# A change to a kernel

A Trainium2 kernel in Tile for eight cores. Each change is traced through the code before it is run; then its result is given, and at the end why.

## The inputs

From the reference program:

~~~python
D_MODEL = 1024
BATCH = 1
SEQ = 2048
DEPTH = 1
CHUNK = 64
QBLOCK = 128
EPS = 1e-6
NEG_INF = -1e30
DA_HEADS = 4
DA_QK_DIM = 64
DA_V_DIM = 128
DA_WIDTH = DA_HEADS * DA_V_DIM
GDN_HEADS = 4
GDN_K_DIM = 128
GDN_V_DIM = 128
GDN_WIDTH = GDN_HEADS * GDN_V_DIM
CONV_K = 4
GDN_CONV_DIM = 2 * GDN_HEADS * GDN_K_DIM + GDN_HEADS * GDN_V_DIM
N_BRANCH = 2
N_GROUPS = 4
EXPERTS_PER_GROUP = 8
N_EXPERTS = N_GROUPS * EXPERTS_PER_GROUP
TOP_K = 2
D_EXPERT = 512
MOE_BLOCK = 128
IN_SPLITS = [DA_HEADS * 2 * DA_QK_DIM, DA_HEADS * 2 * DA_QK_DIM, DA_HEADS * DA_V_DIM,
             GDN_HEADS * GDN_K_DIM, GDN_HEADS * GDN_K_DIM, GDN_HEADS * GDN_V_DIM, GDN_HEADS * GDN_V_DIM,
             GDN_HEADS, GDN_HEADS, N_BRANCH * D_MODEL]
D_IN = sum(IN_SPLITS)
kernel_name = 'hybrid_diffattn_gdn_hmoe_adaln'
~~~

The reference program's inputs, by name, type and shape, before any split over the cores:

~~~text
x: bfloat16 [1, 2048, 1024]
c: bfloat16 [1, 1024]
w_ada: bfloat16 [1, 1024, 6144]
b_ada: bfloat16 [1, 6144]
norm1_gain: bfloat16 [1, 1024]
w_in: bfloat16 [1, 1024, 5640]
da_q_norm: bfloat16 [1, 64]
da_k_norm: bfloat16 [1, 64]
da_lambda_q1: bfloat16 [1, 64]
da_lambda_k1: bfloat16 [1, 64]
da_lambda_q2: bfloat16 [1, 64]
da_lambda_k2: bfloat16 [1, 64]
da_out_norm: bfloat16 [1, 128]
gdn_conv: bfloat16 [1, 4, 1536]
gdn_a_log: bfloat16 [1, 4]
gdn_dt_bias: bfloat16 [1, 4]
gdn_out_norm: bfloat16 [1, 128]
w_branch_a: bfloat16 [1, 512, 1024]
w_branch_b: bfloat16 [1, 512, 1024]
w_out: bfloat16 [1, 1024, 1024]
norm2_gain: bfloat16 [1, 1024]
w_group: bfloat16 [1, 1024, 4]
b_group: bfloat16 [1, 4]
w_router: bfloat16 [1, 1024, 32]
b_router: bfloat16 [1, 32]
w1: bfloat16 [1, 32, 1024, 512]
w3: bfloat16 [1, 32, 1024, 512]
w2: bfloat16 [1, 32, 512, 1024]
~~~

## The kernel

This version passes the check below. Parts that the changes do not touch are left out, as marked.

~~~python
import math
import numpy as np
import ml_dtypes
import concourse.bass as bass
from concourse import mybir
from concourse.kernels.custom_comms import mesh
F = mybir.dt.float32
H = mybir.dt.float16
FR = mybir.dt.float32r
B = mybir.dt.bfloat16
I32 = mybir.dt.int32
U32 = mybir.dt.uint32
ACT = mybir.ActivationFunctionType
OP = mybir.AluOpType
AX = mybir.AxisListType
G8 = [list(range(8))]
EPS = 1e-6
def input_shard_spec():
    c8 = ("core_a", "core_b", "hbm")
    return {"w_ada": (None, None, c8), "b_ada": (None, c8)}
def _consts():
    i = np.arange(128)
# ... lines 23 to 55 left out
    for r in range(8):
        misc[r, :, 0] = 0.0 if r == 0 else 1.0
        for j in range(4):
            misc[r, :, 1 + j] = r + 8 * j
# ... lines 60 to 63 left out
def kernel(tc, ins, outs):
    nc = tc.nc
    dbg = {o.name: o for o in outs[1:]}
    V, S, T, P = nc.vector, nc.scalar, nc.tensor, nc.gpsimd
# ... lines 68 to 78 left out
    with es:
        pc = es.enter_context(tc.sbuf_pool(name="pc", bufs=1))
        ps = es.enter_context(tc.psum_pool(name="ps", bufs=1))
        def psum(shape, dt=F, tag="mm", name="pst"):
            return ps.tile(shape, dt, tag=tag, bufs={"mm": 3, "tp": 2, "at": 3}[tag], name=name)
        rows = pc.tile([96, 128], B, name="rows")
# ... lines 85 to 90 left out
        csb = pc.tile([128, 1280], B, name="csb")
        nc.sync.dma_start(csb[:, 0:128], d_cb[:, 0:128])
        wada = pm.tile([128, 8, 768], B, name="wada")
# ... lines 94 to 96 left out
        xo = pc.tile([128, 2, 1024], B, name="xo")
        xh = pm.tile([8, 1024], B, name="xh")
# ... lines 99 to 102 left out
        misc = pc.tile([128, 8], F, name="misc")
        nc.sync.dma_start(misc[:], d_misc[bass.ds(pid, 1), :, :].rearrange("o p f -> p (o f)"))
        cst = pc.tile([128, 642], F, name="cst")
# ... lines 106 to 111 left out
        ident_ = pc.tile([128, 128], F, name="ident_")
        V.tensor_copy(ident_[:], csb[:, 0:128])
        ident = ident_[:]
        identb = csb[:, 0:128]
        identr = pc.tile([128, 128], FR, name="identr")
        V.tensor_copy(identr[:], identb)
        identh = pc.tile([128, 128], H, name="identh")
        V.tensor_copy(identh[:], identb)
        ones2r = pc.tile([128, 2], FR, name="ones2r")
        V.memset(ones2r[:].bitcast(F), 1.0)
        half2r = pc.tile([128, 2], FR, name="half2r")
        V.memset(half2r[:].bitcast(F), 0.0)
        V.memset(half2r[0:64, 0:1].bitcast(F), 1.0)
        V.memset(half2r[64:128, 1:2].bitcast(F), 1.0)
        negh = pc.tile([128, 1], F, name="negh")
        V.memset(negh[:], -0.5)
        def rsq(dst, src, eps):
            V.tensor_scalar(dst, src, eps, None, OP.add)
            P.tensor_tensor(dst, dst, negh[0:dst.shape[0], :].to_broadcast(list(dst.shape)), OP.pow)
        cols = pc.tile([128, 96], F, name="cols")
        pcol = psum([128, 96], B, tag="tp")
        T.transpose(pcol[:, 0:22], rows[0:22, :], identb[0:22, 0:22])
        V.tensor_copy(cols[:, 0:22], pcol[:, 0:22])
        pcol = psum([128, 96], B, tag="tp")
        T.transpose(pcol[:], rows[:], identb[0:96, 0:96])
        V.tensor_copy(cols[:, 22:96], pcol[:, 22:96])
        conv_c = lambda t, j: cols[:, 30 + t * 12 + j:31 + t * 12 + j]
        V.tensor_scalar(cols[:, 78:79], cols[:, 78:79], 0.8, None, OP.mult)
        V.tensor_scalar(cols[:, 79:80], cols[:, 79:80], 0.5, None, OP.mult)
        V.tensor_scalar(cols[64:128, 80:81], cols[64:128, 80:81], 8.0, None, OP.mult)
        modc = pc.tile([128, 48], F, name="modc")
        th = pm.tile([128, 8], F, name="th")
        S.activation(th[:], cols[:, 0:8], ACT.Tanh, scale=0.5)
        sc = pm.tile([128, 8], F, name="sc")
        V.scalar_tensor_tensor(sc[:], th[:], 1.0, cols[:, 0:8], OP.add, OP.mult)
        V.tensor_scalar(sc[:], sc[:], 0.5, None, OP.mult)
        s2 = pm.tile([128, 8, 2], B, name="s2")
# ... lines 149 to 154 left out
        m6 = pm.tile([128, 6], F, name="m6")
        m12 = pm.tile([128, 12], F, name="m12")
        V.tensor_copy(m12[:], pmod[:])
        mv = m12[:].rearrange("p (j t) -> p j t", t=2)
        V.tensor_tensor(m6[:], mv[:, :, 0], mv[:, :, 1], OP.add)
        V.tensor_tensor(m6[:], m6[:], cols[:, 8:14], OP.add)
        m8 = pc.tile([128, 8, 6], F, name="m8")
        mesh.tile_mesh_allgather_device(tc, m8[:], m6[:], "R P F -> S P R F", replica_groups=G8)
        V.tensor_copy(modc[:], m8[:].rearrange("p r j -> p (r j)"))
        dta = pc.tile([128, 2], B, name="dta")
        lt = pc.tile([128, 4, 64], B, name="lt")
        A1 = pc.tile([128, 8], F, name="A1")
        V.scalar_tensor_tensor(A1[:], modc[:, 8:16], 1.0, cols[:, 14:22], OP.add, OP.mult)
        V.tensor_scalar(A1[:], A1[:], 32.0, None, OP.mult)
        A2 = pc.tile([128, 8], F, name="A2")
        es_r = ExitStack()
        recv = es_r.enter_context(tc.sbuf_pool(name="recv", bufs=1))
        RA = recv.tile([97, 8, 512], FR, name="RA")
        RV = recv.tile([128, 8, 260], H, name="RV")
        RB = recv.tile([128, 8, 512], H, name="RB")
        RG = recv.tile([128, 8, 4], F, name="RG")
        zt = pc.tile([128, 2, 512], H, name="zt")
        gt = pc.tile([128, 2, 2048], H, name="gt")
        es_w = ExitStack()
        pw = es_w.enter_context(tc.sbuf_pool(name="pw", bufs=1))
        hT = pw.tile([128, 8, 2, 132], H, name="hT")
        def xnorm(dst, src, n):
            junk = pm.tile([128, 1024], F, tag="junk", bufs=1, name="junk")
            ss = pm.tile([128, 1], F, tag="ss", bufs=3, name="ss")
            S.activation(junk[0:n, :], src, ACT.Square, accum_out=ss[0:n, :])
            rsq(ss[0:n, :], ss[0:n, :], 1024 * EPS)
            S.activation(dst, src, ACT.Copy, scale=ss[0:n, 0:1])
        xn = pm.tile([128, 2, 1024], F, name="xn")
        xhn = pm.tile([8, 1024], F, name="xhn")
        for t in range(2):
            xnorm(xn[:, t, :], xo[:, t, :], 128)
        xnorm(xhn[:], xh[:], 8)
        pth = psum([128, 8, 8], tag="at")
        for k in range(8):
            T.transpose(pth[:, k, :], xhn[:, k * 128:(k + 1) * 128], ident[0:8, 0:8])
        for k2 in range(4):
# ... lines 196 to 200 left out
            for dk in range(2):
                k = 2 * k2 + dk
                if dk:
                    V.tensor_scalar(hT[:, k, :, 4:132], pt[:, dk, :, :], A1[:, k:k + 1], modc[:, k:k + 1], OP.mult, OP.add)
                else:
                    S.activation(hT[:, k, :, 4:132], pt[:, dk, :, :], ACT.Identity, scale=A1[:, k:k + 1], bias=modc[:, k:k + 1])
        for k in range(8):
# ... lines 208 to 214 left out
        recvC = pC.tile([128, 8, 384], H, name="recvC")
        wa = pC.tile([128, 4, 1024], B, name="wa")
        wbb = pC.tile([128, 4, 1024], B, name="wbb")
        wo = pC.tile([128, 8, 1024], B, name="wo")
        es_s = ExitStack()
        psnd = es_s.enter_context(tc.sbuf_pool(name="psnd", bufs=1, side="right"))
        def load_cols(c0, n=512, hold=None):
            wf = pw.tile([128, 8, 512], B, tag="wf", bufs=5, name="wf")
            for hh in range(2):
                if hold is not None:
                    V.tensor_copy(wf[0:1, hh * 4, 0:2], hold)
                nc.sync.dma_start(wf[:, hh * 4:hh * 4 + 4, 0:n], w_in[hh * 512:(hh + 1) * 512, c0:c0 + n].rearrange("(k p) f -> p k f", p=128))
            return wf
        def tokmm(wf, n, t):
            pq = psum([128, 512], tag="mm")
            for k in range(8):
                T.matmul(pq[:, 0:n], hT[:, k, t, 4:132], wf[:, k, 0:n], start=(k == 0), stop=(k == 7))
            return pq
        def gates_z(c, wf):
            for t in range(2):
                pq = tokmm(wf, 512, t)
                tt = pw.tile([128, 512], F, tag="tz", bufs=2, name="tz")
                S.activation(tt[:], pq[:], ACT.Tanh, scale=0.5)
                if c == 4:
                    V.scalar_tensor_tensor(zt[:, t, :], tt[:], 1.0, pq[:], OP.add, OP.mult)
                else:
                    V.tensor_scalar(gt[:, t, c * 512:(c + 1) * 512], tt[:], 0.5, 0.5, OP.mult, OP.add)
        gcol = lambda c: 3072 if c == 4 else 3592 + c * 512
        sendB = psnd.tile([128, 8, 512], H, tag="send", name="sendB")
        sendG = psnd.tile([128, 8, 4], F, name="sendG")
        gv = sendG[:].rearrange("p (h t) e -> p t h e", t=2)
        for sec in range(3):
            wf = load_cols(1536 + sec * 512, hold=m8[0:1, 7, 0:2] if sec else None)
            if sec == 0:
                V.tensor_copy(cst[0:1, 0:2], m8[0:1, 7, 0:2])
                V.tensor_copy(csb[0:1, 128:130], m8[0:1, 7, 0:2])
            wg = load_cols(gcol((4, 0, 1)[sec]), hold=m8[0:1, 7, 0:2] if sec == 0 else None)
            if sec == 0:
                nc.sync.dma_start(cst[:], d_cf[:, :])
                nc.sync.dma_start(csb[:, 128:1280], d_cb[:, 128:1280])
            if sec < 2:
                psc = psum([128, 4, 2, 2], tag="tp")
            for hd in range(4):
                j = sec * 4 + hd
                pq = psum([128, 2, 132], tag="mm")
                for k in range(8):
                    T.matmul(pq[:], wf[:, k, hd * 128:(hd + 1) * 128], hT[:, k, :, :], start=(k == 0), stop=(k == 7))
                y = pw.tile([128, 2, 128], F, tag="y", bufs=3, name="y")
# ... lines 263 to 265 left out
                tt = pw.tile([128, 2, 128], F, tag="tt", bufs=3, name="tt")
                S.activation(tt[:], y[:], ACT.Tanh, scale=0.5)
                if sec < 2:
                    dst = sendB[:, 2 * hd:2 * hd + 2, sec * 128:sec * 128 + 128]
                    V.scalar_tensor_tensor(dst, tt[:], 1.0, y[:], OP.add, OP.mult)
                    sq = pw.tile([128, 2, 128], FR, tag="sq", bufs=2, name="sq")
                    P.tensor_tensor(sq[:], dst, dst, OP.mult)
                    for t in range(2):
                        T.matmul(psc[:, hd, t, :], sq[:, t, :], ones2r[:], start=True, stop=True)
                    src, c0 = [sendB[:, 2 * hd + t, 128:256] for t in range(2)], 256
                else:
                    sv = pw.tile([128, 2, 128], H, tag="sv", bufs=2, name="sv")
                    V.scalar_tensor_tensor(sv[:], tt[:], 1.0, y[:], OP.add, OP.mult)
                    src, c0 = [sv[:, t, :] for t in range(2)], 384
                if sec:
                    pt = psum([128, 2, 128], H, tag="at")
                    for t in range(2):
                        T.transpose(pt[:, t, :], src[t], identh[:])
                    S.mul(sendB[:, 2 * hd:2 * hd + 2, c0:c0 + 128], pt[:], 1.0 if sec == 1 else 0.5)
                if hd == 1:
                    gates_z((4, 0, 1)[sec], wg)
            if sec < 2:
                for t in range(2):
                    V.tensor_copy(gv[:, t, :, 2 + sec], psc[:, :, t, 0])
        wf = load_cols(3584, 8)
        for t in range(2):
            pq = tokmm(wf, 8, t)
            V.tensor_copy(gv[:, t, :, 0:2], pq[:, 0:8].rearrange("p (e h) -> p h e", e=2))
        mesh.tile_mesh_alltoall_device(tc, RG[:], sendG[:], replica_groups=G8)
        mesh.tile_mesh_alltoall_device(tc, RB[:], sendB[:], replica_groups=G8)
        sendV = psnd.tile([128, 8, 260], H, name="sendV")
        sv4 = sendV[:].rearrange("p s (t d) -> p s t d", d=130)
        V.memset(sv4[:, :, :, 128:129], 1.0)
        V.memset(sv4[:, :, :, 129:130], 0.0)
        wf = load_cols(1024)
        for t in range(2):
            pq = tokmm(wf, 512, t)
            src = pq[:].rearrange("p (h d) -> p h d", d=128)
            dst = sv4[:, :, t, 0:128].rearrange("p (h m) d -> p h m d", m=2)
            V.tensor_copy(dst[:, :, 0, :], src)
            S.copy(dst[:, :, 1, :], src)
        mesh.tile_mesh_alltoall_device(tc, RV[:], sendV[:], replica_groups=G8)
        sendQ = psnd.tile([64, 8, 512], FR, tag="send", name="sendQ")
        wqk = [load_cols(0), load_cols(512)]
        wfs = pw.tile([128, 8, 8, 2, 64], B, name="wfs")
        for qk in range(2):
            for hh in range(2):
                src_ = wqk[qk][:, hh * 4:hh * 4 + 4, :].rearrange("p k (s d) -> p k s d", d=64)
                V.tensor_copy(wfs[:, hh * 4:hh * 4 + 4, :, qk, :], src_) if qk == 0 else S.copy(wfs[:, hh * 4:hh * 4 + 4, :, qk, :], src_)
        for g in range(2):
            raw4 = pw.tile([128, 4, 256], F, tag="si4", bufs=2, name="raw4")
            psc = psum([128, 4, 2, 2], tag="tp")
            for s in range(4):
                pq = psum([128, 2, 128], tag="mm")
                for k in range(8):
                    T.matmul(pq[:], wfs[:, k, g * 4 + s, :, :].rearrange("p e d -> p (e d)"), hT[:, k, :, 4:132], start=(k == 0), stop=(k == 7))
                pqf = pq[:].rearrange("p t f -> p (t f)")
                V.tensor_copy(raw4[:, s, :], pqf)
                sq = pw.tile([128, 256], FR, tag="sq", bufs=2, name="sq")
                S.activation(sq[:], pqf, ACT.Square)
                for t in range(2):
                    T.matmul(psc[:, s, t, :], sq[:, t * 128:(t + 1) * 128], half2r[:], start=True, stop=True)
            rq = pw.tile([128, 16], F, tag="rq", bufs=2, name="rq")
            rsq(rq[:], psc[:].rearrange("p s t e -> p (s t e)"), 64 * EPS)
            rqr = pw.tile([128, 16, 64], FR, tag="rqr2", bufs=1, name="rqr2")
            P.tensor_copy(rqr[:], rq[:].unsqueeze(2).to_broadcast([128, 16, 64]))
            for s in range(4):
                pr_ = psum([128, 2, 128], tag="at")
                for t in range(2):
                    T.matmul(pr_[:, t, :], rqr[:, (s * 2 + t) * 2:(s * 2 + t) * 2 + 2, :].rearrange("p e d -> p (e d)"), identr[:], start=True, stop=True)
                prf = pr_[:].rearrange("p t f -> p (t f)")
                V.scalar_tensor_tensor(sendQ[:, g * 4 + s, 0:256], raw4[0:64, s, :], cols[0:64, 80:81], prf[0:64, :], OP.mult, OP.mult)
                V.scalar_tensor_tensor(sendQ[:, g * 4 + s, 256:512], raw4[64:128, s, :], cols[64:128, 80:81], prf[64:128, :], OP.mult, OP.mult)
        mesh.tile_mesh_alltoall_device(tc, RA[0:64, :, :], sendQ[:], replica_groups=G8)
        V.memset(RA[64:96, :, :].bitcast(F), 0.0)
        V.memset(RA[96:97, :, 256:512].bitcast(F), 1.0)
        nc.sync.dma_start(dta[:, 0:1], ins["gdn_dt_bias"][0, bass.ds(pid // 2, 1)].partition_broadcast(128))
        nc.sync.dma_start(dta[:, 1:2], ins["gdn_a_log"][0, bass.ds(pid // 2, 1)].partition_broadcast(128))
        for n, nm in enumerate(("da_lambda_q1", "da_lambda_k1", "da_lambda_q2", "da_lambda_k2")):
            nc.sync.dma_start(lt[:, n, :], ins[nm][0, :].partition_broadcast(128))
        am = recv.tile([128, 256], B, name="am")
        nc.sync.dma_start(am[:], d_cm[bass.ds(pid, 1), :, :].rearrange("o p f -> p (o f)"))
        nc.sync.dma_start(RA[64:65, :, :].rearrange("p r f -> p (r f)").bitcast(F), d_sl[bass.ds(pid, 1), :, :].rearrange("o p f -> p (o f)"))
# ... lines 349 to 352 left out
        for wt_, nm_, kk in ((wa, "w_branch_a", 4), (wbb, "w_branch_b", 4), (wo, "w_out", 8)):
            S.copy(wt_[0:1, 0, 0:2], hold)
            nc.sync.dma_start(wt_[:], ins[nm_][0].rearrange("(k p) f -> p k f", p=128))
        d_y = [nc.dram_tensor("d_y%d" % c, [2048, 512], B) for c in range(2)]
        d_yr = [nc.dram_tensor("d_yr%d" % c, [2048, 512], B) for c in range(2)]
        zr = pc.tile([128, 512], B, name="zr")
        V.memset(zr[:], 0.0)
        S.mul(zr[0:1, 0:2], hold, 0.0)
        for c in range(2):
            for hh in range(2):
                nc.sync.dma_start(d_y[c][hh * 1024:(hh + 1) * 1024, :].rearrange("(c p) f -> p c f", p=128), zr[:].unsqueeze(1).to_broadcast([128, 8, 512]))
        nlam = pc.tile([128, 1], F, name="nlam")
        with tc.sbuf_pool(name="plam", bufs=1) as pl:
            pr = pl.tile([128, 2, 64], F, name="pr")
            V.tensor_tensor(pr[:], lt[:, 0::2, :], lt[:, 1::2, :], OP.mult)
            sm = pl.tile([128, 2], F, name="sm")
            V.tensor_reduce(sm[:], pr[:], AX.X, OP.add)
            ex = pl.tile([128, 2], F, name="ex")
# ... lines 371 to 373 left out
        if "d_RA" in dbg:
            nc.sync.dma_start(dbg["d_RA"][:, :, :], RA[0:64].bitcast(F))
            nc.sync.dma_start(dbg["d_RV"][:, :, :], RV[:])
            nc.sync.dma_start(dbg["d_RB"][:, :, :], RB[:])
            nc.sync.dma_start(dbg["d_RG"][:, :, :], RG[:])
            nc.sync.dma_start(dbg["d_z"][:, :, :], zt[:])
        if "stop1" in dbg:
            return
        g2b = pc.tile([128, 1024], F, name="g2b")
        g1b = pC.tile([128, 1024], F, name="g1b")
        wr = pC.tile([128, 8, 36], B, name="wr")
        S.copy(wr[0:1, 0, 0:2], hold)
        S.copy(wr[0:1, 0, 32:34], hold)
        nc.sync.dma_start(wr[:, :, 0:32], ins["w_router"][0].rearrange("(k p) f -> p k f", p=128))
        nc.sync.dma_start(wr[:, :, 32:36], ins["w_group"][0].rearrange("(k p) f -> p k f", p=128))
        rb = pC.tile([128, 36], B, name="rb")
        nc.sync.dma_start(rb[:, 0:32], ins["b_router"][0, :].partition_broadcast(128))
        nc.sync.dma_start(rb[:, 32:36], ins["b_group"][0, :].partition_broadcast(128))
        wrf = pC.tile([128, 8, 36], F, name="wrf")
        rbf = pC.tile([128, 36], F, name="rbf")
        def prepare():
            for dst, c0 in ((g1b, 16), (g2b, 40)):
                for hh in range(2):
                    pb = psum([128, 512], tag="tp")
                    for k in range(4):
                        T.matmul(pb[:, k * 128:(k + 1) * 128], modc[:, c0 + hh * 4 + k:c0 + hh * 4 + k + 1].to_broadcast([128, 128]), ident, start=True, stop=True)
                    S.copy(dst[:, hh * 512:(hh + 1) * 512], pb[:])
            P.tensor_copy(wrf[:], wr[:])
            pb = psum([128, 36], tag="tp")
            for k in range(8):
                T.matmul(pb[:], modc[:, 24 + k:25 + k].to_broadcast([128, 128]), wrf[:, k, :], start=(k == 0), stop=(k == 7))
            V.tensor_tensor(rbf[:], pb[:], rb[:], OP.add)
            for k in range(8):
                P.tensor_scalar(wrf[:, k, :], wrf[:, k, :], A2[:, k:k + 1], None, OP.mult)
        sendC = psnd.tile([128, 8, 384], H, tag="send", name="sendC")
# ... lines 409 to 412 left out
        onesf = pg.tile([128, 128], F, name="onesf")
        V.memset(onesf[:], 1.0)
        onesh = pg.tile([128, 128], H, name="onesh")
        V.memset(onesh[:], 1.0)
        dtf = pg.tile([128, 2], F, name="dtf")
# ... lines 418 to 420 left out
        zb = pg.tile([128, 2, 8], F, name="zb")
        V.tensor_scalar(zb[:, 0, :], RG[:, :, 1], dtf[:, 0:1], None, OP.add)
        V.tensor_scalar(zb[:, 1, :], RG[:, :, 0], -1.0, None, OP.mult)
        ab = pg.tile([128, 2, 8], F, name="ab")
        S.activation(ab[:], zb[:], ACT.Abs)
        ln4 = pg.tile([128, 4, 8], F, name="ln4")
        S.activation(ln4[:, 0:2, :], ab[:], ACT.Exp, scale=-1.0)
        V.tensor_scalar(ln4[:, 0:2, :], ln4[:, 0:2, :], 1.0, None, OP.add)
        V.tensor_scalar(ln4[:, 2:4, :], RG[:, :, 2:4].rearrange("p t e -> p e t"), 4 * EPS, None, OP.add)
        S.activation(ln4[:], ln4[:], ACT.Ln)
        sp = pg.tile([128, 2, 8], F, name="sp")
        V.scalar_tensor_tensor(sp[:], zb[:], 0.0, ln4[:, 0:2, :], OP.max, OP.add)
        ggc = pg.tile([128, 8], F, name="ggc")
        V.tensor_scalar(ggc[:], sp[:, 0, :], dtf[:, 1:2], None, OP.mult)
        lnq = pg.tile([128, 8], F, name="lnq")
        V.tensor_scalar(lnq[:], ln4[:, 2, :], -0.5, -0.5 * math.log(128.0), OP.mult, OP.add)
        lnk = pg.tile([128, 8], F, name="lnk")
        V.tensor_scalar(lnk[:], ln4[:, 3, :], -0.5, None, OP.mult)
        gh = pg.tile([128, 2, 8], F, name="gh")
# ... lines 440 to 445 left out
        gcl = pg.tile([128, 16], F, name="gcl")
        gc, gl = gcl[:, 0:8], gcl[:, 8:16]
        egl = pg.tile([128, 2, 8], F, name="egl")
        V.tensor_copy(gcl[:], p1[:, 0:16])
        S.activation(egl[:].rearrange("p a t -> p (a t)"), p1[:, 16:32], ACT.Exp)
        row2 = pg.tile([128, 2, 8], F, name="row2")
        V.tensor_tensor(row2[:, 0, :], gc, lnq[:], OP.add)
        gk = pg.tile([128, 8], F, name="gk")
        V.tensor_tensor(gk[:], lnk[:], sp[:, 1, :], OP.subtract)
        V.tensor_tensor(row2[:, 1, :], gc, gk[:], OP.add)
        hl = pg.tile([128, 2, 2, 8], H, name="hl")
        V.tensor_copy(hl[:, :, 0, :], row2[:])
        V.tensor_tensor(hl[:, :, 1, :], row2[:], hl[:, :, 0, :], OP.subtract)
        nbc = pg.tile([128, 8], F, name="nbc")
        V.tensor_tensor(nbc[:], lnk[:], gc, OP.subtract)
        ex3 = pg.tile([128, 3, 8], F, name="ex3")
# ... lines 462 to 465 left out
        QD = pg.tile([128, 8, 128], FR, name="QD")
        KV = pg.tile([128, 8, 256], H, name="KV")
        QK = pg.tile([128, 8, 128], H, name="QK")
        kd = pg.tile([128, 8, 128], H, name="kd")
        TT = pg.tile([128, 8, 128], H, name="TT")
        es_g2 = ExitStack()
        pg2 = es_g2.enter_context(tc.sbuf_pool(name="pg2", bufs=1, side="right"))
        DG = pg2.tile([128, 4, 8, 128], H, name="DG")
        for n in range(4):
            (V, P)[n % 2].tensor_tensor(DG[:, n, :, :], identh[:].unsqueeze(1).to_broadcast([128, 8, 128]), hl[:, n // 2, n % 2, :].unsqueeze(2).to_broadcast([128, 8, 128]), OP.mult)
        LT = pg2.tile([128, 8, 128], H, name="LT")
        Tm = pg2.tile([128, 8, 128], H, name="Tm")
        P.tensor_copy(Tm[:], ident.unsqueeze(1).to_broadcast([128, 8, 128]))
        P.tensor_copy(TT[:], ident.unsqueeze(1).to_broadcast([128, 8, 128]))
        for q4 in range(2):
            sl4 = slice(q4 * 4, q4 * 4 + 4)
            dg = lambda n: DG[:, n, sl4, :]
            msk = csb[:, 128:256].unsqueeze(1).to_broadcast([128, 4, 128])
            dts = []
            for n in range(2):
# ... lines 486 to 489 left out
                DT = pg2.tile([128, 4, 128], F, tag="DT%d" % n, bufs=2, name="DT")
# ... lines 491 to 496 left out
            er = pg2.tile([128, 4, 128], F, tag="er", bufs=2, name="er")
# ... lines 498 to 500 left out
            for t in range(4):
                T.matmul(pk[:, t, :], RB[:, q4 * 4 + t, 128:256], RB[:, q4 * 4 + t, 128:256], start=True, stop=True)
            for t in range(4):
                T.matmul(pq[:, t, :], RB[:, q4 * 4 + t, 128:256], RB[:, q4 * 4 + t, 0:128], start=True, stop=True)
            V.tensor_tensor(LT[:, sl4, :], pk[:], dts[1][:], OP.mult)
            V.tensor_tensor(QK[:, sl4, :], pq[:], dts[0][:], OP.mult)
            P.tensor_tensor(QD[:, sl4, :], RB[:, sl4, 0:128], er[:], OP.mult)
        for n, (dst, c0) in enumerate(((kd[:], 256), (KV[:, :, 0:128], 256), (KV[:, :, 128:256], 384))):
            for q4 in range(2):
                sl4 = slice(q4 * 4, q4 * 4 + 4)
                P.tensor_tensor(dst[:, sl4, :], RB[:, sl4, c0:c0 + 128], ex3[:, n, sl4].unsqueeze(2).to_broadcast([128, 4, 128]), OP.mult)
        for n in range(6):
            for q4 in range(2):
                sl4 = slice(q4 * 4, q4 * 4 + 4)
                LM = pg2.tile([128, 4, 128], H, tag="LM", bufs=3, name="LM")
                V.tensor_tensor(LM[:], LT[:, sl4, :], csb[:, 256 + n * 128:384 + n * 128].unsqueeze(1).to_broadcast([128, 4, 128]), OP.mult)
                px_ = psum([128, 4, 128], tag="mm")
                for a in range(4):
                    T.matmul(px_[:, a, :], LM[:, a, :], Tm[:, q4 * 4 + a, :], start=True, stop=True)
                X = pg2.tile([128, 4, 128], H, tag="X", bufs=2, name="X")
                S.copy(X[:], px_[:])
                py = psum([128, 4, 128], tag="mm")
                for a in range(4):
# ... lines 524 to 532 left out
        uu = pg3.tile([128, 8, 128], H, name="uu")
        AT = pg3.tile([128, 16, 128], FR, name="AT")
        G = pg3.tile([128, 8, 128], FR, name="G")
        St = pg3.tile([128, 17, 256], FR, name="St")
        for t in range(8):
            pu = psum([128, 256], tag="mm")
            T.matmul(pu[:], TT[:, t, :], KV[:, t, :], start=True, stop=True)
            wf_ = pg3.tile([128, 128], H, tag="wf_", bufs=2, name="wf_")
            S.copy(wf_[:], pu[:, 0:128])
            S.copy(uu[:, t, :], pu[:, 128:256])
            pA = psum([128, 3, 128], tag="mm")
            T.matmul(pA[:, 0, :], wf_[0:64, :], kd[0:64, t, :], start=True, stop=True)
# ... lines 545 to 547 left out
            for a in range(2):
                V.scalar_tensor_tensor(AT[:, 2 * t + a, :], ident, egl[:, a, t:t + 1], (pA1[:] if a else pA[:, 0, :]), OP.mult, OP.subtract)
            V.tensor_tensor(QD[:, t, :], QD[:, t, :].bitcast(F), pA[:, 2, :], OP.subtract)
        V.memset(St[:, 0, 0:128].bitcast(F), 0.0)
# ... lines 552 to 557 left out
        SE = pg3.tile([128, 8, 128], F, name="SE")
        mesh.tile_mesh_allgather_device(tc, SE[:], St[:, 16, 0:128].bitcast(F), "R P F -> S P R F", replica_groups=G8)
        for t in range(8):
            pG = psum([128, 128], tag="mm")
            for a in range(2):
                T.matmul(pG[:, a * 64:a * 64 + 64], St[:, 2 * t + a, 128:256], QD[:, t, a * 64:a * 64 + 64], start=True, stop=True)
            S.copy(G[:, t, :], pG[:])
            po = psum([128, 2, 128], tag="mm")
            T.matmul(po[:], QK[:, t, :], uu[:, t, :].unsqueeze(1).to_broadcast([128, 2, 128]), start=True, stop=False)
            T.matmul(po[:], QD[:, t, :], St[:, 2 * t:2 * t + 2, 0:128], start=False, stop=True)
            S.copy(sendC[0:64, t, 256:384], po[0:64, 0, :])
            S.copy(sendC[64:128, t, 256:384], po[64:128, 1, :])
        Sin = pg3.tile([128, 128], FR, name="Sin")
        V.tensor_scalar(Sin[:], SE[:, bass.ds((pid // 2) * 2, 1), :].rearrange("p o f -> p (o f)"), misc[:, 5:6], None, OP.mult)
# ... lines 572 to 578 left out
        with tc.sbuf_pool(name="pat", bufs=1) as pt_:
            mx = pt_.tile([128, 16, 4], F, name="mx")
            nm = pt_.tile([128, 16], F, name="nm")
            V.memset(mx[:], -3e38)
            def grp(n, off, c, m):
                t, r0 = c // 2, (c % 2) * 4
                return RA[0:n, r0:r0 + m, off + t * 128:off + t * 128 + 128]
            def scores_max(g):
                for i in range(4 * g, 4 * g + 4):
                    for c in range(g + 1):
                        m = 4 if c < g else i - 4 * g + 1
                        n = m * 128
                        pq = psum([128, 512], tag="at")
# ... lines 592 to 599 left out
                nr = pt_.tile([4, 128], FR, tag="nr", bufs=2, name="nr")
# ... lines 601 to 603 left out
            def attend(g):
                PT = []
                for kt in range(4 * g + 4):
# ... lines 607 to 612 left out
                    e = pt_.tile([128, 512], H, tag="PT%d" % (npt[0] % 24), bufs=1, name="PT")
# ... lines 614 to 616 left out
                for rr_ in range(4):
# ... lines 618 to 621 left out
                    il = pt_.tile([128, 1], F, tag="il", bufs=3, name="il")
# ... lines 623 to 630 left out
        es_g.close()
        mesh.tile_mesh_alltoall_device(tc, recvC[:], sendC[:], replica_groups=G8)
        es_s.close()
        es_r.close()
# ... lines 635 to 638 left out
        rall = pc.tile([128, 8, 8], F, name="rall")
        gidx = pc.tile([128, 4], U32, name="gidx")
        px1 = es.enter_context(tc.sbuf_pool(name="px1", bufs=1))
        x1 = px1.tile([128, 2, 1024], F, name="x1")
        d_hall = nc.dram_tensor("d_hall", [2048, 1024], B)
        es_1 = ExitStack()
        pwm = es_1.enter_context(tc.sbuf_pool(name="pwm", bufs=1))
        w1 = pwm.tile([128, 32, 512], B, name="w1")
        w3 = pwm.tile([128, 32, 512], B, name="w3")
        for j in range(4):
            S.copy(w1[0:1, j * 8, 0:2], recvC[0:1, 7, 382:384])
            S.copy(w3[0:1, j * 8, 0:2], recvC[0:1, 7, 382:384])
            nc.sync.dma_start(w1[:, j * 8:(j + 1) * 8, :], ins["w1"][0, bass.ds(pid + 8 * j, 1), :, :].rearrange("o (k p) f -> p (o k) f", p=128))
            nc.sync.dma_start(w3[:, j * 8:(j + 1) * 8, :], ins["w3"][0, bass.ds(pid + 8 * j, 1), :, :].rearrange("o (k p) f -> p (o k) f", p=128))
        with tc.sbuf_pool(name="po", bufs=1, side="right") as po_:
            oaT = po_.tile([128, 4, 256], H, name="oaT")
            obT = po_.tile([128, 4, 256], H, name="obT")
            rv = recvC[:].rearrange("p (h m) f -> p h m f", m=2)
            for t in range(2):
                oa = po_.tile([128, 4, 128], F, tag="oa", bufs=2, name="oa")
                V.scalar_tensor_tensor(oa[:], rv[:, :, 1, t * 128:t * 128 + 128], nlam[:, 0:1], rv[:, :, 0, t * 128:t * 128 + 128], OP.mult, OP.add)
                ob = rv[:, :, t, 256:384]
                ss = po_.tile([128, 8], F, tag="ss8", bufs=2, name="ss8")
                sq = po_.tile([128, 4, 128], F, tag="sq8", bufs=2, name="sq8")
                jk = po_.tile([128, 128], F, tag="jk", bufs=2, name="jk")
# ... lines 664 to 668 left out
                fin = po_.tile([128, 8], F, tag="fin", bufs=2, name="fin")
                V.tensor_scalar(fin[:], ss[:], 2.645e36, None, OP.is_lt)
                rsq(ss[:], ss[:], EPS)
                V.tensor_tensor(ss[:], ss[:], fin[:], OP.mult)
                oah = po_.tile([128, 4, 128], H, tag="oah", bufs=2, name="oah")
                obh = po_.tile([128, 4, 128], H, tag="obh", bufs=2, name="obh")
                zv = zt[:, t, :].rearrange("p (h d) -> p h d", d=128)
                for h in range(4):
                    V.scalar_tensor_tensor(obh[:, h, :], ob[:, h, :], ss[:, 4 + h:5 + h], zv[:, h, :], OP.mult, OP.mult)
                    V.tensor_scalar(oah[:, h, :], oa[:, h, :], ss[:, h:h + 1], None, OP.mult)
                for src, dst, gcol in ((oah, oaT, 78), (obh, obT, 79)):
                    pt = psum([128, 4, 128], H, tag="tp")
                    for h in range(4):
                        T.transpose(pt[:, h, :], src[:, h, :], identh[:])
                    S.activation(dst[:, :, t * 128:(t + 1) * 128], pt[:], ACT.Copy, scale=cols[:, gcol:gcol + 1])
            mT = po_.tile([128, 8, 256], H, name="mT")
            x1r = po_.tile([128, 2, 8, 128], F, name="x1r")
            xb = po_.tile([128, 2, 1024], B, name="xb")
            pay = po_.tile([128, 2, 4], F, name="pay")
            gxf = po_.tile([128, 4], F, name="gxf")
            def send_rows(t):
                mesh.tile_mesh_allgather_device(tc, d_hall[t * 1024:(t + 1) * 1024, :].rearrange("(r p) f -> p r f", p=128), xb[:, t, :], "R P F -> S P R F", replica_groups=G8)
            for t in range(2):
                ma = po_.tile([128, 2, 1024], H, tag="ma", bufs=2, name="ma")
# ... lines 693 to 702 left out
                for hh in range(2):
                    pt = psum([128, 4, 128], tag="tp")
                    for k in range(4):
                        ks_ = slice((hh * 4 + k) * 128, (hh * 4 + k + 1) * 128)
                        for n in range(2):
                            T.matmul(pt[:, k, :], ma[:, n, ks_], identh[:], start=(n == 0), stop=(n == 1))
                    S.copy(mT[:, hh * 4:hh * 4 + 4, t * 128:(t + 1) * 128], pt[:])
                for c in range(2):
                    cs = slice(c * 512, (c + 1) * 512)
# ... lines 712 to 714 left out
                    tg = po_.tile([128, 512], F, tag="tg", bufs=2, name="tg")
                    V.tensor_tensor(tg[:], pm_[:], g1b[:, cs], OP.mult)
                    P.tensor_tensor(x1[:, t, cs], tg[:], xo[:, t, cs], OP.add)
                junk = po_.tile([128, 1024], B, tag="junk2", bufs=2, name="junk2")
                ssx = po_.tile([128, 1], F, tag="ssx", bufs=2, name="ssx")
                S.activation(junk[:], x1[:, t, :], ACT.Square, accum_out=ssx[:])
                rsq(ssx[:], ssx[:], 1024 * EPS)
                S.activation(xb[:, t, :], x1[:, t, :], ACT.Copy, scale=ssx[:, 0:1])
                if t == 0:
# ... lines 724 to 732 left out
                lg = po_.tile([128, 36], F, tag="lg", bufs=2, name="lg")
                V.scalar_tensor_tensor(lg[:], pl_[:], ssx[:, 0:1], rbf[:], OP.mult, OP.add)
                sm = po_.tile([128, 12], F, tag="rsm", bufs=2, name="rsm")
# ... lines 736 to 740 left out
                V.tensor_scalar(sm[:, 8:12], sm[:, 8:12], 1e30, -1e30, OP.mult, OP.add)
                V.tensor_tensor(lg[:, 0:32].rearrange("p (g e) -> p g e", e=8), lg[:, 0:32].rearrange("p (g e) -> p g e", e=8), sm[:, 8:12].unsqueeze(2).to_broadcast([128, 4, 8]), OP.add)
                v8 = po_.tile([128, 8], F, tag="v8", bufs=2, name="v8")
                i8 = po_.tile([128, 8], U32, tag="i8", bufs=2, name="i8")
# ... lines 745 to 753 left out
                e7 = po_.tile([128, 2], U32, tag="e7", bufs=2, name="e7")
# ... lines 755 to 757 left out
            pidx = po_.tile([128, 1], F, name="pidx")
            V.tensor_copy(pidx[:], csb[:, 1168:1169])
            V.tensor_scalar(gxf[:], gxf[:], pidx[:, 0:1], None, OP.add)
            V.tensor_copy(gidx[:], gxf[:])
            mesh.tile_mesh_allgather_device(tc, rall[:], pay[:].rearrange("p t f -> p (t f)"), "R P F -> S P R F", replica_groups=G8)
            send_rows(1)
        es_o.close()
# ... lines 765 to 769 left out
        NB = 7
        with tc.sbuf_pool(name="pe", bufs=1, side="right") as pe:
            w2 = pe.tile([128, 16, 1024], B, name="w2")
            rl = rall[:].rearrange("p r (t f) -> p (r t) f", f=4)
            M4 = pe.tile([128, 4, 16], F, name="M4")
            Mb = pe.tile([128, 2, 4, 16], F, name="Mb")
            evb = misc[:, 1:5].unsqueeze(2).to_broadcast([128, 4, 16])
            for n in range(2):
                V.tensor_tensor(Mb[:, n, :, :], rl[:, :, n].unsqueeze(1).to_broadcast([128, 4, 16]), evb, OP.is_equal)
            V.tensor_tensor(M4[:], Mb[:, 0, :, :], Mb[:, 1, :, :], OP.add)
            onesf = pe.tile([128, 128], F, name="onesf2")
# ... lines 781 to 785 left out
            tot = pe.tile([128, 64], F, name="tot")
            V.tensor_copy(tot[:], pp[:, 64:128])
            d0 = pe.tile([128, 4, 16], F, name="d0")
            V.memset(d0[:], 1.0)
            V.memset(d0[:, :, 0:1], 0.0)
            inc = pe.tile([128, 4, 16], F, name="inc")
            V.tensor_tensor_scan(inc[:].rearrange("p j t -> p (j t)"), d0[:].rearrange("p j t -> p (j t)"), tot[:], 0.0, OP.mult, OP.add)
            nblk = pe.tile([128, 4], F, name="nblk")
            cmpt = pe.tile([128, 4, 16], F, name="cmpt")
            thr = pe.tile([128, 16], F, name="thr")
            V.tensor_scalar(thr[:], cst[:, 512:528], 128.0, None, OP.mult)
            V.tensor_tensor(cmpt[:], inc[:, :, 15:16].to_broadcast([128, 4, 16]), thr[:].unsqueeze(1).to_broadcast([128, 4, 16]), OP.is_gt)
            V.tensor_reduce(nblk[:], cmpt[:], AX.X, OP.add)
            bend = pe.tile([128, 4], F, name="bend")
            one4 = pe.tile([128, 4], F, name="one4")
            V.memset(one4[:], 1.0)
            V.tensor_tensor_scan(bend[:], one4[:], nblk[:], 0.0, OP.mult, OP.add)
            bst = pe.tile([128, 4], F, name="bst")
            V.tensor_tensor(bst[:], bend[:], nblk[:], OP.subtract)
            V.tensor_scalar(bst[:], bst[:], 128.0, None, OP.mult)
            pos = pe.tile([128, 4, 16], F, name="pos")
            V.tensor_tensor(pos[:], inc[:], tot[:].rearrange("p (j t) -> p j t", t=16), OP.subtract)
            V.tensor_tensor(pos[:], pos[:], pp[:, 0:64].rearrange("p (j t) -> p j t", t=16), OP.add)
            V.tensor_tensor(pos[:], pos[:], bst[:].unsqueeze(2).to_broadcast([128, 4, 16]), OP.add)
            V.tensor_scalar(pos[:], pos[:], 1.0, None, OP.add)
            V.tensor_tensor(pos[:], pos[:], M4[:], OP.mult)
            ms = pe.tile([128, 2, 16], F, name="ms")
            wt = pe.tile([128, 2, 16], F, name="wt")
# ... lines 814 to 816 left out
            gs = pe.tile([128, 16], F, name="gs")
            V.tensor_reduce(gs[:], pos[:].rearrange("p j t -> p t j"), AX.X, OP.add)
            V.tensor_scalar(gs[:], gs[:], -1.0, None, OP.add)
            bex_ = pe.tile([128, 20, 4], F, name="bex_")
            V.tensor_tensor(bex_[:], cst[:, 512:532].unsqueeze(2).to_broadcast([128, 20, 4]), bend[:].unsqueeze(1).to_broadcast([128, 20, 4]), OP.is_ge)
            be_ = pe.tile([128, 24], F, name="be_")
            V.tensor_reduce(be_[:, 0:20], bex_[:], AX.X, OP.add)
            V.tensor_scalar(be_[:, 0:20], be_[:, 0:20], 3.0, None, OP.min)
            V.tensor_scalar(be_[:, 20:21], bend[:, 3:4], float(-NB), 0.0, OP.add, OP.max)
            bei = pe.tile([128, 24], I32, name="bei")
            V.tensor_copy(bei[:, 0:21], be_[:, 0:21])
            vals = pe.tile([128, 16, 6], B, name="vals")
            V.tensor_copy(vals[:, :, 0], csb[:, 1152:1168])
            V.tensor_copy(vals[:, :, 1], csb[:, 1169:1185])
            V.tensor_copy(vals[:, :, 2], csb[:, 1168:1169].to_broadcast([128, 16]))
            V.tensor_copy(vals[:, :, 3], wt[:, 0, :])
            V.tensor_tensor(vals[:, :, 4], wt[:, 0, :], vals[:, :, 3], OP.subtract)
            V.memset(vals[:, :, 5], 1.0)
            gi_ = pe.tile([128, 3, 16], I32, name="gi_")
# ... lines 836 to 838 left out
            sb_ = pe.tile([128, 2, 16], F, name="sb_")
            V.tensor_copy(sb_[:], gi_[:, 1:3, :])
            OH = pe.tile([128, 16, 128], B, name="OH")
            ohs = lambda e, r: e.tensor_tensor(OH[:, r, :], cst[:, 512:640].unsqueeze(1).to_broadcast([128, r.stop - r.start, 128]), sb_[:, 0, r].unsqueeze(2).to_broadcast([128, r.stop - r.start, 128]), OP.is_equal)
            def table(nb, bsrc, tag):
                bq = pe.tile([128, 16, nb], B, name="bq" + tag)
                V.tensor_tensor(bq[:], bsrc.unsqueeze(1).to_broadcast([128, 16, nb]), sb_[:, 1, :].unsqueeze(2).to_broadcast([128, 16, nb]), OP.is_equal)
                vb = pe.tile([128, 16, nb, 6], B, name="vb" + tag)
                P.tensor_tensor(vb[:], bq[:].unsqueeze(3).to_broadcast([128, 16, nb, 6]), vals[:].unsqueeze(2).to_broadcast([128, 16, nb, 6]), OP.mult)
                if not tag:
                    ohs(V, slice(0, 16))
# ... lines 850 to 852 left out
                sl = pe.tile([128, nb, 6], F, name="sl" + tag)
                V.tensor_copy(sl[:], pv[:].rearrange("p (b v) -> p b v", v=6))
                fx = pe.tile([128, 4, nb], F, name="fx" + tag)
                V.scalar_tensor_tensor(fx[:, 0, :], sl[:, :, 1], 128.0, sl[:, :, 2], OP.mult, OP.add)
                ix = pe.tile([128, 2, nb], U32, name="ix" + tag)
# ... lines 858 to 865 left out
            def gather(gcol, tag="xg", bufs=NB):
                xg = pe.tile([128, 1024], B, tag=tag, bufs=bufs, name="xg")
                P.indirect_dma_start(out=xg[:], out_offset=None, in_=d_hall[:, :], in_offset=bass.IndirectOffsetOnAxis(ap=gcol, axis=0))
                return xg
            def up(xg, ev):
                xT = pe.tile([128, 8, 128], B, tag="xT", bufs=2, name="xT")
# ... lines 872 to 874 left out
                for k in range(8):
                    if k % 2:
                        V.tensor_scalar(xT[:, k, :], pt[:, k, :], A2[:, k:k + 1], modc[:, 24 + k:25 + k], OP.mult, OP.add)
                    else:
                        S.activation(xT[:, k, :], pt[:, k, :], ACT.Identity, scale=A2[:, k:k + 1], bias=modc[:, 24 + k:25 + k])
                p1 = psum([128, 512], tag="mm")
# ... lines 881 to 885 left out
                th = pe.tile([128, 512], F, tag="th", bufs=2, name="th")
                S.activation(th[:], p1[:], ACT.Silu)
                hid = pe.tile([128, 512], B, tag="hid", bufs=2, name="hid")
                V.tensor_tensor(hid[:], th[:], p3[:], OP.mult)
                return hid
            def turn(hid, tag="hT2", bufs=NB):
                pt2 = psum([128, 4, 128], B, tag="tp")
                for k in range(4):
                    T.transpose(pt2[:, k, :], hid[:, k * 128:(k + 1) * 128], identb)
                hT2 = pe.tile([128, 4, 128], B, tag=tag, bufs=bufs, name="hT2")
                V.tensor_copy(hT2[:], pt2[:])
                return hT2
            def down(hT2, wts, ev, c, wcol, scol):
                py = psum([128, 512], tag="at")
                for k in range(4):
                    T.matmul(py[:], hT2[:, k, :], (wts[:, k, c * 512:(c + 1) * 512] if isinstance(ev, int) else wts[:, bass.ds(ev * 4 + k, 1), c * 512:(c + 1) * 512].rearrange("p o f -> p (o f)")), start=(k == 0), stop=(k == 3))
                yo = pe.tile([128, 512], B, tag="yo", bufs=6, name="yo")
                V.scalar_tensor_tensor(yo[:], py[:], wcol, g2b[:, c * 512:(c + 1) * 512], OP.mult, OP.mult)
                ii = P.indirect_dma_start(out=d_y[c][:, :], out_offset=bass.IndirectOffsetOnAxis(ap=scol, axis=0), in_=yo[:], in_offset=None, bounds_check=2047, oob_is_err=False)
                ii = ii.ins
                if not isinstance(ev, int):
                    tc.declare_no_dep(ii, group="sc%d" % c, reason="distinct rows") if scs[c] else None
                    tc.add_to_no_dep_group("sc%d" % c, ii)
                    scs[c] = True
# ... lines 910 to 912 left out
            bnum = pe.tile([128, 1], F, name="bnum")
            V.memset(bnum[:], float(NB))
            with tc.For_i(0, nx, 1) as iv:
# ... lines 916 to 918 left out
                w2d = pe.tile([128, 4, 1024], B, tag="w2d", bufs=1, name="w2d")
# ... lines 920 to 936 left out
            for c in range(2):
                for b in range(NB):
                    down(hTs[b], w2, evs[b], c, fx[:, 2, b:b + 1], ix[:, 1, b:b + 1])
                mesh.tile_mesh_alltoall_device(tc, d_yr[c][:, :].rearrange("(s p j) f -> p s (j f)", s=8, p=128), d_y[c][:, :].rearrange("(s p j) f -> p s (j f)", s=8, p=128), "R P S F -> S P R F", replica_groups=G8)
            es_1.close()
            pev = es.enter_context(tc.sbuf_pool(name="pev", bufs=1))
            for c in range(2):
                cs = slice(c * 512, (c + 1) * 512)
                ob_ = pe.tile([128, 2, 512], B, tag="ob_", bufs=2, name="ob_")
                every = pev.tile([128, 8, 1024], B, tag="every", bufs=2, name="every")
                for t in range(2):
                    ya = pe.tile([128, 512], B, tag="ya", bufs=2, name="ya")
                    yb = pe.tile([128, 512], B, tag="yb", bufs=2, name="yb")
                    for n, yy in ((0, ya), (1, yb)):
                        P.indirect_dma_start(out=yy[:], out_offset=None, in_=d_yr[c][:, :], in_offset=bass.IndirectOffsetOnAxis(ap=gidx[:, 2 * t + n:2 * t + n + 1], axis=0))
                    ys = pe.tile([128, 512], F, tag="ys", bufs=2, name="ys")
                    V.tensor_tensor(ys[:], ya[:], x1[:, t, cs], OP.add)
                    V.tensor_tensor(ob_[:, t, :], ys[:], yb[:], OP.add)
                mesh.tile_mesh_allgather_device(tc, every[:], ob_[:].rearrange("p t f -> p (t f)"), "R P F -> S P R F", replica_groups=G8)
                for t in range(2):
                    nc.sync.dma_start(outs[0][0][t * 1024:(t + 1) * 1024, cs].rearrange("(r p) f -> p r f", r=8), every[:, :, t * 512:(t + 1) * 512])
~~~

## The check

Each version is built for the chip and then run in the instruction-level simulator with its race detector on. The run must end, and the outputs must be finite and agree with the reference within bounds. A version can fail by a data race, a semaphore race, a deadlock, NaN or inf, wrong values, a read of memory that it has not written, or a refusal by the build. The simulator fills memory that was never written with NaN and refuses most reads of bytes that still belong to an earlier tile. Tile gives a tile its slot at its first write; tiles of one tag take their slots in the order in which the code first writes them, while other ready work may be reordered; a deadlock over slots is found when the kernel is built. The race detector takes semaphore waits and drains, with what follows from them, as order. Queue order serves between TensorE's matmuls and transposes, except in the row-tile case below; on another engine it does not order a compute instruction's write after an earlier compute instruction's read, whatever the distance. It also counts as data races, when nothing orders them, two engines on one PSUM bank and 32-partition quadrant, reads included; two matmuls from different row tiles of one tiling mode into one bank and quadrant; and two Pool instructions in which different Q7 cores both read or both write the same 16 partitions, the cores being counted from each operand's start partition. A wait on an engine's compute instruction covers its earlier compute instructions. Most reads of SBUF or PSUM bytes last written under another tensor's name are refused, padding included.

## Change 1, to the kernel above

~~~diff
--- before.py
+++ after.py
@@ -128,6 +128,19 @@
         def rsq(dst, src, eps):
             V.tensor_scalar(dst, src, eps, None, OP.add)
             P.tensor_tensor(dst, dst, negh[0:dst.shape[0], :].to_broadcast(list(dst.shape)), OP.pow)
+        def rsq_v(pool, dst, src, eps, tag):
+            shp = list(dst.shape)
+            xx, tf, ti = (pool.tile(shp, d, tag=tag + n, bufs=2, name=tag + n) for d, n in ((F, "x"), (F, "f"), (I32, "i")))
+            V.tensor_scalar(xx[:], src, eps, None, OP.add)
+            V.tensor_single_scalar(ti[:], xx[:].bitcast(I32), 1, OP.arith_shift_right)
+            V.tensor_copy(tf[:], ti[:])
+            V.tensor_scalar(tf[:], tf[:], -1.0, 1597463007.0, OP.mult, OP.add)
+            V.tensor_copy(ti[:], tf[:])
+            y = ti[:].bitcast(F)
+            for n in range(3):
+                V.scalar_tensor_tensor(tf[:], y, -0.5, y, OP.mult, OP.mult)
+                V.tensor_tensor(tf[:], tf[:], xx[:], OP.mult)
+                V.scalar_tensor_tensor(dst if n == 2 else y, tf[:], 1.5, y, OP.add, OP.mult)
         cols = pc.tile([128, 96], F, name="cols")
         pcol = psum([128, 96], B, tag="tp")
         T.transpose(pcol[:, 0:22], rows[0:22, :], identb[0:22, 0:22])
@@ -171,8 +184,8 @@
         recv = es_r.enter_context(tc.sbuf_pool(name="recv", bufs=1))
         RA = recv.tile([97, 8, 512], FR, name="RA")
         RV = recv.tile([128, 8, 260], H, name="RV")
-        RB = recv.tile([128, 8, 512], H, name="RB")
-        RG = recv.tile([128, 8, 4], F, name="RG")
+        RB = recv.tile([128, 8, 520], H, name="RB")
+        RG = RB[:, :, 512:520].bitcast(F)
         zt = pc.tile([128, 2, 512], H, name="zt")
         gt = pc.tile([128, 2, 2048], H, name="gt")
         es_w = ExitStack()
@@ -240,9 +253,9 @@
                 else:
                     V.tensor_scalar(gt[:, t, c * 512:(c + 1) * 512], tt[:], 0.5, 0.5, OP.mult, OP.add)
         gcol = lambda c: 3072 if c == 4 else 3592 + c * 512
-        sendB = psnd.tile([128, 8, 512], H, tag="send", name="sendB")
-        sendG = psnd.tile([128, 8, 4], F, name="sendG")
-        gv = sendG[:].rearrange("p (h t) e -> p t h e", t=2)
+        sendB = psnd.tile([128, 8, 520], H, tag="send", name="sendB")
+        sendG = sendB[:, :, 512:520].bitcast(F)
+        gv = sendG.rearrange("p (h t) e -> p t h e", t=2)
         for sec in range(3):
             wf = load_cols(1536 + sec * 512, hold=m8[0:1, 7, 0:2] if sec else None)
             if sec == 0:
@@ -291,8 +304,7 @@
         for t in range(2):
             pq = tokmm(wf, 8, t)
             V.tensor_copy(gv[:, t, :, 0:2], pq[:, 0:8].rearrange("p (e h) -> p h e", e=2))
-        mesh.tile_mesh_alltoall_device(tc, RG[:], sendG[:], replica_groups=G8)
-        mesh.tile_mesh_alltoall_device(tc, RB[:], sendB[:], replica_groups=G8)
+        mesh.tile_mesh_alltoall_device(tc, RB[:].bitcast(F), sendB[:].bitcast(F), replica_groups=G8)
         sendV = psnd.tile([128, 8, 260], H, name="sendV")
         sv4 = sendV[:].rearrange("p s (t d) -> p s t d", d=130)
         V.memset(sv4[:, :, :, 128:129], 1.0)
@@ -326,9 +338,9 @@
                 for t in range(2):
                     T.matmul(psc[:, s, t, :], sq[:, t * 128:(t + 1) * 128], half2r[:], start=True, stop=True)
             rq = pw.tile([128, 16], F, tag="rq", bufs=2, name="rq")
-            rsq(rq[:], psc[:].rearrange("p s t e -> p (s t e)"), 64 * EPS)
+            rsq_v(pw, rq[:], psc[:].rearrange("p s t e -> p (s t e)"), 64 * EPS, "rn")
             rqr = pw.tile([128, 16, 64], FR, tag="rqr2", bufs=1, name="rqr2")
-            P.tensor_copy(rqr[:], rq[:].unsqueeze(2).to_broadcast([128, 16, 64]))
+            S.copy(rqr[:], rq[:].unsqueeze(2).to_broadcast([128, 16, 64]))
             for s in range(4):
                 pr_ = psum([128, 2, 128], tag="at")
                 for t in range(2):
~~~

### Trace

1. Hunks in order.
 - Hunk 1 defines `rsq_v`: three tiles per call, tags `rnx` (F), `rnf` (F) and `rni` (I32), two buffers each, and a chain of Vector instructions.
 - Hunk 2 widens `RB` from `[128, 8, 512]` to `[128, 8, 520]` H, and turns `RG` into the view `RB[:, :, 512:520].bitcast(F)`.
 - Hunk 3 does the same for `sendB`/`sendG` and rebuilds `gv` from the view.
 - Hunk 4 merges two all-to-alls into one, on F views of `RB` and `sendB`.
 - Hunk 5 uses `rsq_v` for `rq`, and moves the broadcast copy into `rqr` from Pool to Scalar.

2. View shapes. A row of `sendB` is 8 × 520 × 2 = 8320 bytes. Per destination there are 1040 bytes, with the tail at byte 1024. In F elements the view is [128, 8, 4] with destination step 260 and offset 256. 520 and 512 are even and byte 1024 is a multiple of 4, so the F view starts on its element size, as the Trainium skill's SBUF page requires. `gv` splits 8 into h = 4, t = 2: t steps 260, h steps 520, e steps 1. `gv[:, t, :, 2 + sec]` is [128, 4], matching `psc[:, :, t, 0]`. `gv[:, t, :, 0:2]` is [128, 4, 2], matching `pq[:, 0:8].rearrange("p (e h) -> p h e", e=2)`.

3. Is every byte of `sendB` written before the merged send reads it? Destinations are `2 * hd` and `2 * hd + 1` for hd 0 to 3, so all 8.
 - sec 0 writes columns 0:128; sec 1 writes 128:256, and its transposes give 256:384.
 - sec 2 writes 384:512 with `c0 = 384`.
 - Of the tail, e = 2 comes from sec 0 and e = 3 from sec 1; the `load_cols(3584, 8)` loop gives e = 0 and 1 for both t.
 That totals 512 + 4 × 2 = 520 halves in each of 8 blocks. All are traced above the send, under the name `sendB`, so no hole reaches the transfer.

4. Could a DMA through an F view alter or invalidate halves? Source and destination are both F, so no cast is involved, and neither is float32r. An F word with all-ones exponent would need its high half to have all five fp16 exponent bits set, which a finite fp16 value never has. The word count per destination is 260 on both sides. Columns 0:512 land as H where they left as H, and the tail lands as F.

5. Readers of `RB` and `RG`. `RG[:, :, 1]`, `RG[:, :, 0]` and `RG[:, :, 2:4].rearrange("p t e -> p e t")` slice a 3-D view just as they sliced the tile: [128, 8], [128, 8] and [128, 2, 8], the last matching `ln4[:, 2:4, :]`. Matmul operands `RB[:, q4 * 4 + t, 128:256]` keep unit step, 128 columns and dim 0 as the partition. The Pool products use `RB[:, sl4, c0:c0 + 128]`, whose maximum column is 511, clear of the tail. `RG[:]` and `RB[:]` in the debug block serve only the debug outputs. The lines defining `hold` and the matmul of `p1` are left out and not judged.

6. The `send` tag has one slot, shared by `sendB` (8320 bytes), `sendQ` (8 × 512 × 4 = 16384) and `sendC` (6144). The slot size is still 16384. `sendQ` is first written in the g loop, after every access of `sendB` has been traced. Does the longer life of `sendB` form a cycle? The merged send needs only the `load_cols(3584, 8)` products, and those need `hT` and a `wf` slot; neither waits on `sendQ`. The release comes after the send, and the slot order sendB, sendQ, sendC stands. No cycle forms.

7. The removed all-to-all carried only `RG`. Its consumers now depend on the one transfer into `RB`, by accesses to that tile, and Tile makes the waits. Nothing printed waits on a separate semaphore for `RG`. All cores run the same sequence, so the collective order agrees across cores.

8. Space: `recv` gains 128 bytes in `RB` and loses 128 of `RG`; `psnd` loses 128; `pw` gains 3 × 2 × 64 = 384. The growth is small, and the full total cannot be formed from the printed lines.

9. `rsq_v` arithmetic. `xx = psc + 64 * EPS` is positive. The shift takes the bits as I32 in and I32 out with amount 1; the skill's raw-bit section says shifts work on the raw 32-bit lane. `tensor_copy(tf, ti)` rounds an integer near 5e8 to fp32, an error of at most 16. Negating and adding 1597463007 gives a value near 1e9, with rounding of tens of units out of 2^23 per binade: negligible for a seed. For x = 1: bits 0x3F800000, shifted 532676608, seed integer 1064786399, which is about 0.966.

10. Newton steps: `tf = (y * -0.5) * y`, then `* xx`, then `(tf + 1.5) * y`. The sign is right: y(1.5 − 0.5xy²). From 0.966: tf = −0.4666, y = 0.9983; next about 0.999996; the third is at fp32 rounding. The worst seed error of about 3.4 % becomes about 1.8e-3, 5e-6, then rounding. The third trip writes `dst`, `rq[:]`, and all 16 columns are covered.

11. Operands and ordering. Each instruction in `rsq_v` has at most one PSUM input: only the first reads `psc`, [128, 16] after the rearrange. All SBUF operands start at partition 0, so no mixed-quadrant pair arises. Do back-to-back Vector dependencies, `tf` then `tf`, go unordered? The skill warns that the drain alone does not make a same-engine read safe, so a semaphore is needed; Tile tracks these accesses on the tiles `xx`, `tf` and `ti` and emits it. The bitcast `y` stays within the tile of `ti`, so its name does not change. In-place `y` is elementwise at identical addresses, both sides 4 bytes wide.

12. Buffers: g runs twice, and each tag has two slots, so neither trip waits on the other.

13. `S.copy(rqr[:], rq[:].unsqueeze(2).to_broadcast([128, 16, 64]))` reads F with a zero innermost step and writes FR [128, 16, 64], both in SBUF. Scalar writing FR already occurs at `S.activation(sq[:], pqf, ACT.Square)`. With `rqr2` at one slot, g = 1 waits for g = 0's four `pr_` groups, which depend on nothing from g = 1.

14. Weighing: the riskiest new access is the merged send reading the tail of `sendB`. It is closed by `V.tensor_copy(gv[:, t, :, 0:2], ...)` together with `V.tensor_copy(gv[:, t, :, 2 + sec], ...)`, both on the same tile before the send. What remains is a builder objection to the width-changing bitcast of a strided slice, which no printed line suggests: the steps divide evenly. The forecast is a pass.

Verdict before the run: it passes the check (chance of passing: 88 in 100).

### Result

The version passed the check.

## Why change 1 passed

A near version produced NaN or inf:

~~~text
concourse.bass_interp.WorkerFailure: Worker process crashed during simulation: 1 (exit code 1), 5 (exit code 1)
Worker 1 raised bass_rust.NonfiniteError: sendB_328 has 7 nan elements, 0.010516826923076924%
(The other workers' errors are in this exception's `raised`, and on stderr.)
~~~

From that version to this one:

~~~diff
--- before.py
+++ after.py
@@ -305,5 +305,5 @@
             pq = tokmm(wf, 8, t)
             V.tensor_copy(gv[:, t, :, 0:2], pq[:, 0:8].rearrange("p (e h) -> p h e", e=2))
-        mesh.tile_mesh_alltoall_device(tc, RB[:], sendB[:], replica_groups=G8)
+        mesh.tile_mesh_alltoall_device(tc, RB[:].bitcast(F), sendB[:].bitcast(F), replica_groups=G8)
         sendV = psnd.tile([128, 8, 260], H, name="sendV")
         sv4 = sendV[:].rearrange("p s (t d) -> p s t d", d=130)
~~~

The place most likely to break was the view under which one transfer carries two dtypes. `sendB` holds fp16 in columns 0:512 and, through `sendG = sendB[:, :, 512:520].bitcast(F)`, four fp32 words per destination.

The near version sent `sendB[:]` as H. Each fp32 word was then two fp16 elements. A low half is arbitrary mantissa bits, and when its bits 14 to 10 are all ones it reads as fp16 NaN or inf.

The message names `sendB_328` with 7 nan elements, 0.010516826923076924%. That is 7 of 66560 = 128 × 520, one destination's block in halves. Which columns held them is not printed; likely the tail's low halves.

`mesh.tile_mesh_alltoall_device(tc, RB[:].bitcast(F), sendB[:].bitcast(F), replica_groups=G8)` cures it. The tail is read as the fp32 it is. A pair of fp16 values read as fp32 has eight exponent bits that include the high half's five, so finite halves cannot give NaN or inf. No cast occurs, so the bits are unchanged.

The rule, that the transfer's source is checked for finiteness in its access dtype, is read from the message's element count and from the one line that differs. A bit-for-bit copy under the H view on a chip: not run.

The trace in hindsight. Step 4 decided it: "all five fp16 exponent bits set, which a finite fp16 value never has". It leaves unsaid that the H view would fail; step 14 instead ranked the unwritten tail first.

Step 6 is false in "needs only the `load_cols(3584, 8)` products": the send also needs every write of sec 0 to 2, as step 3 lists. The absence of a cycle stands.

Step 9 is false in "an error of at most 16": from `xx` = 2 up, the shifted integer reaches 2^29, fp32 spacing is 64, and the error is up to 32; still negligible. It also says "shifts work on the raw 32-bit lane", while the section that it cites names only logical shifts there, and the code uses `OP.arith_shift_right`; for the positive `xx` the two shifts agree.

The pass settles step 14's doubt about the strided bitcast and step 13's copy, argued partly from an existing FR write. Step 5 left the omitted `hold` and `p1` lines unjudged.

To carry over. When fp32 fields are packed into an fp16 buffer sent in one collective, check the dtype of the view that the transfer reads: the simulator tests finiteness in that dtype, so ask whether each field's raw bits stay finite under it.
